# A change to a kernel

A Trainium2 kernel in Tile. Each change is traced through the code before it is run; then its result is given, and at the end why.

## The inputs

From the reference program:

~~~python
D_MODEL = 2048
BATCH = 1
SEQ = 256
DEPTH = 1
HEAD_DIM = 64
A_Q_HEADS = 12
A_KV_HEADS = 4
A_GROUP = A_Q_HEADS // A_KV_HEADS
WINDOW = 128
BLOCK = 128
B_HEADS = 12
C_HEADS = 4
C_HEAD_DIM = 128
MEM_TOKENS = 256
N_BRANCHES = 3
A_WIDTH = A_Q_HEADS * HEAD_DIM
A_KV_WIDTH = A_KV_HEADS * HEAD_DIM
B_WIDTH = B_HEADS * HEAD_DIM
C_WIDTH = C_HEADS * C_HEAD_DIM
EPS = 1e-6
NEG = -1e30
IN_SIZES = (A_WIDTH, A_KV_WIDTH, A_KV_WIDTH, A_WIDTH,
            B_WIDTH, B_WIDTH, B_WIDTH, B_WIDTH, B_HEADS,
            C_WIDTH, C_WIDTH,
            N_BRANCHES * D_MODEL)
IN_WIDTH = sum(IN_SIZES)
IN_OFFSETS = tuple(int(o) for o in np.cumsum(IN_SIZES)[:-1])
N_MEM = 256
CONV_WIDTH = D_MODEL // 2
CONV_K = 3
HG_HEADS = 8
HG_KEY_DIM = 128
HG_VAL_DIM = D_MODEL // 2 // HG_HEADS
HG_FWIDTH = HG_HEADS * HG_KEY_DIM
HG_VWIDTH = HG_HEADS * HG_VAL_DIM
HG_CHUNK = 64
LOG_TINY = 1e-30
MEM_HEADS = 4
MEM_HEAD_DIM = D_MODEL // 2 // MEM_HEADS
BRANCH_WIDTH = D_MODEL // 2
def setup_inputs(seed=0):
    out = dict(first_inputs(seed))
    for name, value in second_inputs(seed + 1).items():
        if name != "x":
            out[name + "_2"] = value
    return out
def setup_inputs(seed=0):
    import zlib
    import numpy as np
    out = dict(_drawn_inputs(seed))
    spreads = {}
    factors = {'norm_gain': 6.48,
     'mem_norm_gain': 8.0,
     'q_gain_a': 8.0,
     'k_gain_a': 8.0,
     'sinks_a': 54.904,
     'q_gain_b': 8.0,
     'k_gain_b': 8.0,
     'q_gain_c': 8.0,
     'k_gain_c': 8.0,
     'hg_norm_w_2': 200.0,
     'norm_mix_post_2': 104.276,
     'norm_mem_2': 200.0,
     'norm_ffn_pre_2': 77.742,
     'norm_ffn_post_2': 165.503,
     'conv_ffn_b_2': 200.0,
     'conv_mix_w_2': 4.508,
     'norm_mix_pre_2': 8.0,
     'mem_2': 2.878,
     'w_mem_kv_2': 2.872}
    for name, (base, spread) in spreads.items():
        noise = np.random.default_rng([zlib.crc32(name.encode()), seed]).standard_normal(out[name].shape)
        drawn = base * np.exp(spread * noise) if base else spread * noise
        out[name] = __import__('jax').numpy.asarray(drawn.astype(out[name].dtype))
    for name, factor in factors.items():
        out[name] = (out[name] * factor).astype(out[name].dtype)
    return out
~~~

## The kernel

This version passes the check below. Parts that the changes do not touch are left out, as marked.

~~~python
from contextlib import ExitStack, contextmanager
import concourse.bass as bass
import concourse.tile as tile
from concourse import mybir
from concourse._compat import with_exitstack
from concourse.masks import make_identity
F32 = mybir.dt.float32
F32R = mybir.dt.float32r
BF16 = mybir.dt.bfloat16
I8 = mybir.dt.int8
U8 = mybir.dt.uint8
AF = mybir.ActivationFunctionType
ALU = mybir.AluOpType
AX = mybir.AxisListType
P = 128
S = 256
D = 2048
NP = 8
KP = 4
UC = 256
EPS = 1e-6
NEG = -1e30
FFN = 5632
LN2_60 = 41.58883083359672
TWO_60 = float(2 ** 60)
class Kern:
    TAGS = {"h": 16, "m": 16, "ya": 8, "yb": 8, "ym": 8, "z": 8, "w": 5, "s": 3, "pt": 2, "e": 4}
    BANKS = {"u": 3, "m": 1, "a": 2, "b": 1, "o": 1}
    BOOST = 1500
    def __init__(self, ctx, tc):
        self.tc = tc
        self.nc = tc.nc
        pool = lambda name, **kw: ctx.enter_context(tc.tile_pool(name=name, bufs=1, **kw))
        self.cp = pool("const")
        self.wp = pool("weights")
        self.hp = pool("acts")
        self.pp = pool("psum", space=bass.MemoryType.PSUM)
        self.n = 0
        self.now = self.next = self.rowed = 0
        self.jobs = []
        self.exps = True
    def const(self, shape, dt=F32, name="c"):
        self.n += 1
        return self.cp.tile(shape, dt, name=f"{name}{self.n}", tag=f"{name}{self.n}")
    def t(self, tag, dt=F32, shape=None):
        self.n += 1
        return self.hp.tile(shape or [P, 2, S], dt, name=f"{tag}{self.n}", tag=tag,
                            bufs=self.TAGS[tag])
    def of(self, tag):
        return lambda dt=F32: self.t(tag, dt)
    def wide(self, tag):
        return self.t(tag, shape=[P, 2 * UC])
    def w(self):
        return self.t("w")
    def e(self, shape=None):
        return self.t("e", shape=shape or [P, S])
    def small(self, cols, name="sm", bufs=6, p=P):
        self.n += 1
        return self.hp.tile([p, cols], F32, name=f"{name}{self.n}", tag=name, bufs=bufs)
    def stat(self):
        return self.small(2, "st", 12)
    def ps(self, tag, shape=None):
        self.n += 1
        return self.pp.tile(shape or [P, 2, S], F32, name=f"{tag}{self.n}", tag=tag,
                            bufs=self.BANKS[tag])
    def first(self, boost=1):
        return self.tc.high_priority(offset=int(boost * self.BOOST))
    def exp_ln(self):
        self.tc.keep_in_program_order(
            self.nc.scalar.preload_act_table_set("natural_log_exp_and_others"))
    @contextmanager
    def in_order(self, engines):
        traced = self.nc.cur_bb.bb.instructions
        n = len(traced)
        yield
        for eng in engines:
            mine = [i for i in traced[n:] if i.engine == eng]
            for a, b in zip(mine, mine[1:]):
                self.tc.add_manual_dep(
                    b, a.name,
                    mybir.DependencyInfo(mybir.DependencyClass.NoSync, mybir.DependencyReason.DATA),
                    reason="in_order")
    def sigmoid(self, out, x):
        with self.first():
            self.nc.scalar.activation(out, x, AF.Sigmoid)
            if self.jobs or self.exps:
                self.exp_ln()
    def start(self, gen, delay=0):
        job = [self.now + delay, gen]
        self.jobs.append(job)
        if delay == 0:
            self.step(job)
        return job
    def queue(self, gen, gap=2):
        at = max(self.now + 1, self.next)
        self.next = at + gap
        return self.start(gen, at - self.now)
    def step(self, job):
        while True:
            try:
                wait = next(job[1])
            except StopIteration:
                self.jobs.remove(job)
                return
            if wait:
                job[0] = self.now + wait
                return
    def tick(self):
        self.now += 1
        for job in list(self.jobs):
            if job[0] <= self.now:
                self.step(job)
    def finish(self, jobs=None):
        while any(j in self.jobs for j in (list(self.jobs) if jobs is None else jobs)):
            self.tick()
    def piece(self, srcs, nk, cols):
        nc = self.nc
        self.n += 1
        raw, wh, wl = [
            self.wp.tile([P, KP * UC], dt, name=f"{tag}{self.n}", tag=tag, bufs=4)[:, :nk * cols]
            .rearrange("p (k c) -> p k c", k=nk)
            for tag, dt in (("raw", F32), ("wh", F32R), ("wl", F32R))]
        with self.first():
            for c0, src in srcs:
                n = src.shape[2]
                nc.sync.dma_start(out=raw[:, :, c0:c0 + n], in_=src)
            nc.scalar.copy(wh, raw)
            nc.vector.tensor_tensor(wl, raw, wh.bitcast(F32), op=ALU.subtract)
        return wh, wl
    def unit(self, W, kt, c0, acts, tok=False, perm=None, cols=UC, before=None,
             ahead=None, ready=()):
        nc = self.nc
        ps = self.ps("u")
        first, made = True, len(acts)
        for k0 in range(0, kt, KP):
            nk = min(KP, kt - k0)
            if perm is None:
                srcs = [(0, W[:, k0:k0 + nk, c0:c0 + cols])]
            else:
                srcs = [(d, W[:, k0:k0 + nk, s:s + n]) for d, s, n in perm]
            wh, wl = ready[k0 // KP] if ready else self.piece(srcs, nk, cols)
            step = nk if before is None else 2
            for j0 in range(0, nk, step):
                js = range(j0, min(nk, j0 + step))
                if before is not None:
                    while made < min(ahead((k0 + j0) // 2), kt // 2):
                        before(made)
                        made += 1
                order = [(m, j, part) for low in range(2) for m in range(2 if cols > P else 1)
                         for j in js for part in ((2,) if low else (0, 1))]
                for m, j, part in order:
                    kk = k0 + j
                    x = acts[kk // 2][part == 1][:, kk % 2, :]
                    w = wl if part == 2 else wh
                    if tok:
                        out, a, b = ps[:, m, :cols], x[:, m * P:(m + 1) * P], w[:, j, :]
                    else:
                        n = min(P, cols)
                        out, a, b = ps[:n, m, :], w[:, j, m * P:m * P + n], x
                    nc.tensor.matmul(out, lhsT=a, rhs=b, start=first,
                                     stop=kk == kt - 1 and (m, j, part) == order[-1],
                                     skip_group_check=True)
                    first = False
# ... lines 164 to 166 left out
    def rows(self, W, kt, c0, acts, done=None):
        banks = ("u", "u", "u", "a")
        ps = []
        for t in range(2):
            ps.append(self.ps(banks[self.rowed % 4], [P, 2 * UC]))
            self.rowed += 1
        held = []
        def products(t, k0, w):
            for low in range(2):
                for j in range(2):
                    hi, lo = acts[k0 // 2]
                    for x, part in ((hi, 1),) if low else ((hi, 0), (lo, 0)):
                        self.nc.tensor.matmul(
                            ps[t], lhsT=x[:, j, t * P:(t + 1) * P], rhs=w[part][:, j, :],
                            start=k0 + j + low == 0 and x is hi,
                            stop=k0 + 2 == kt and j + low == 2)
        for k0 in range(0, kt, 2):
            w = self.piece([(0, W[:, k0:k0 + 2, c0:c0 + 2 * UC])], 2, 2 * UC)
            if done is None or k0 + 8 < kt:
                for t in range(2):
                    products(t, k0, w)
            else:
                held.append((k0, w))
            if k0 + 2 < kt:
                self.tick()
        if done is not None:
            for t in range(2):
                for piece in held:
                    products(t, *piece)
                done(t, ps[t])
        return ps
    def split(self, src, alloc):
        hi, lo = alloc(F32R), alloc(F32R)
        with self.first():
            self.nc.scalar.copy(hi, src)
            self.nc.vector.tensor_tensor(lo, src, hi.bitcast(F32), op=ALU.subtract)
        return hi, lo
    def rsqrt(self, out, ms):
        t = self.stat() if out.shape[-1] <= 4 else self.t("w", shape=list(out.shape))
        self.nc.scalar.activation(out, ms, AF.Ln, bias=self.eps[:out.shape[0]])
        self.nc.vector.tensor_scalar(t, ms, EPS, None, op0=ALU.add)
        self.rsqrt_end(out, t)
    def rsqrt_end(self, out, t):
        nc = self.nc
        nc.scalar.activation(out, out, AF.Exp, scale=-0.5)
        nc.vector.tensor_tensor(t, t, out, op=ALU.mult)
        nc.vector.scalar_tensor_tensor(t, t, -0.5, out, op0=ALU.mult, op1=ALU.mult)
        nc.vector.scalar_tensor_tensor(out, t, 1.5, out, op0=ALU.add, op1=ALU.mult)
    def rs_of(self, ss, boost=1):
        nc = self.nc
        n = ss.shape[1]
        with self.first(boost):
            ms, rs = self.stat()[:, :n], self.small(2, "rs", 6)[:, :n]
            nc.vector.tensor_reduce(ms, ss, axis=AX.X, op=ALU.add)
            nc.scalar.activation(rs, ms, AF.Ln, bias=self.eps, scale=1.0 / D)
            nc.vector.tensor_scalar(ms, ms, 1.0 / D, EPS, op0=ALU.mult, op1=ALU.add)
            self.rsqrt_end(rs, ms)
        return rs
    def square(self, ss, x, t, c):
        self.n += 1
        junk = self.hp.tile([P, 2 * UC], BF16, name=f"junk{self.n}", tag="junk", bufs=2)
        self.nc.scalar.activation(junk[:, :x.shape[1]], x, AF.Square,
                                  accum_out=ss[:, t, c:c + 1])
    def squares(self, ss, x, c):
        for t in range(2):
            self.square(ss, x[t], t, c)
    def sums(self, n):
        return self.small(2 * n, "ss", 3).rearrange("p (t c) -> p t c", t=2)
    def load_rows(self, src, alloc, eng):
        nat = []
        for c in range(NP):
            x = alloc()
            eng.dma_start(out=x, in_=src[:, :, c * UC:(c + 1) * UC])
            nat.append((x[:, 0, :], x[:, 1, :]))
        return nat
    def turned(self, x, c, gain, alloc, boost=1):
        nc = self.nc
        tp = self.ps("boaa"[c % 4])
        for t in range(2):
            for f in range(2):
                nc.tensor.transpose(tp[:, f, t * P:(t + 1) * P], x[t][:, f * P:(f + 1) * P],
                                    self.ident)
        hi, lo = alloc(F32R), alloc(F32R)
        with self.first(boost):
            gcs = [gain[:, 2 * c + f:2 * c + f + 1] for f in range(2)]
            for f in range(2):
                nc.scalar.mul(hi[:, f, :], tp[:, f, :], gcs[f])
            for f in range(2):
                nc.vector.scalar_tensor_tensor(lo[:, f, :], tp[:, f, :], gcs[f],
                                               hi[:, f, :].bitcast(F32), op0=ALU.mult,
                                               op1=ALU.subtract)
        return hi, lo
    def normed(self, nat, rs, gain, allocs, out):
        for c, x in enumerate(nat):
            for t in range(2):
                self.nc.vector.tensor_scalar(x[t], x[t], rs[:, t:t + 1], None, op0=ALU.mult)
            yield 1
            out.append(self.turned(x, c, gain, allocs[c % len(allocs)]))
    def spread(self, rs, RS):
        nc = self.nc
        ps = self.ps("m", [P, S])
        for t in range(2):
            dg = self.e([P, P])
            nc.vector.tensor_scalar(dg, self.ident, rs[:, t:t + 1], None, op0=ALU.mult)
            nc.tensor.matmul(ps[:, t * P:(t + 1) * P], lhsT=self.ones, rhs=dg, start=True,
                             stop=True)
        nc.vector.tensor_copy(RS, ps)
    def head_norm(self, ps, ones, gain, tag, tick=True):
        nc = self.nc
        out = self.t(tag)
        def job():
            with self.first():
                sq = self.w()
                nc.scalar.activation(sq, ps, AF.Square)
            yield 2
            ms = self.ps("m")
            nc.tensor.matmul(ms.rearrange("p a b -> p (a b)"), lhsT=ones,
                             rhs=sq.rearrange("p a b -> p (a b)"), start=True, stop=True)
            with self.first():
                r = self.w()
                self.rsqrt(r, ms)
                nc.vector.scalar_tensor_tensor(out, ps, gain, r, op0=ALU.mult, op1=ALU.mult)
        self.start(job())
        if tick:
            self.tick()
        return out
    def gated(self, out_ps, sz, hi, lo):
        nc = self.nc
        y = self.e(list(sz.shape))
        nc.vector.tensor_tensor(y, out_ps, sz, op=ALU.mult)
        nc.scalar.copy(hi, y)
        nc.vector.tensor_tensor(lo, y, hi.bitcast(F32), op=ALU.subtract)
    def silu(self, ps, tag):
        nc = self.nc
        out = self.t(tag)
        with self.first():
            sg = self.w()
            self.sigmoid(sg, ps)
            nc.vector.tensor_tensor(out, ps, sg, op=ALU.mult)
        self.tick()
        return out
    def copied(self, ps, tag, scale=None):
        out = self.t(tag)
        with self.first():
            if scale is None:
                self.nc.scalar.copy(out, ps)
            elif isinstance(scale, float):
                self.nc.scalar.mul(out, ps, scale)
            else:
                for t in range(2):
                    self.nc.scalar.mul(out[:, t, :], ps[:, t, :], scale[:, t:t + 1])
        self.tick()
        return out
    def windowed_pt(self, s):
        nc = self.nc
        tp = self.ps("b", [P, 3 * P])
        for i in range(3):
            nc.tensor.transpose(tp[:, i * P:(i + 1) * P], s[:, i * P:(i + 1) * P], self.ident)
        pt = self.t("pt", shape=[P, 3 * P])
        nc.vector.tensor_copy(pt, tp)
        return pt
    def softmax(self, sc):
        nc = self.nc
        m = self.stat()
        nc.vector.tensor_reduce(m, sc, axis=AX.X, op=ALU.max, negate=True)
        p = self.t("s")
        den = self.stat()
        for t in range(2):
            nc.scalar.activation(p[:, t, :], sc[:, t, :], AF.Exp, bias=m[:, t:t + 1],
                                 accum_out=den[:, t:t + 1])
        r = self.stat()
        nc.vector.reciprocal(r, den)
        for t in range(2):
            nc.vector.tensor_scalar(p[:, t, :], p[:, t, :], r[:, t:t + 1], None, op0=ALU.mult)
        return p
    def full_pt(self, p):
        nc = self.nc
        tp = self.ps("b")
        for k in range(2):
            for t in range(2):
                nc.tensor.transpose(tp[:, k, t * P:(t + 1) * P], p[:, t, k * P:(k + 1) * P],
                                    self.ident)
        pt = self.t("pt")
        nc.vector.tensor_copy(pt, tp)
        return pt
@with_exitstack
def body(ctx, tc, ins, out, dbg=None):
    nc = tc.nc
    K = Kern(ctx, tc)
# ... lines 356 to 359 left out
    tok = lambda v: v[0].rearrange("(t p) d -> p t d", p=P)
    rows = lambda v: v.rearrange("o (r c) -> (o r) c", c=P)
    rows3 = lambda v: v.rearrange("o j (r c) -> (o j r) c", c=P)
    nc.scalar.preload_act_table_set("natural_log_exp_and_others")
    K.eps = K.const([P, 1], name="eps")
    nc.vector.memset(K.eps, EPS)
    K.ident = K.const([P, P], name="ident")
    with tc.high_priority():
        make_identity(nc, K.ident)
    def columns(parts, name, eng, bank="b", tag="e"):
        raw = K.t(tag, shape=[P, P])
        n = sum(src.shape[0] for src in parts)
        res = K.const([P, n], name=name)
        n = 0
        for src in parts:
            nr, w = src.shape
            for i in range(P // w):
                eng.dma_start(out=raw[n:n + nr, i * w:(i + 1) * w], in_=src)
            n += nr
        def turn():
            tp = K.ps(bank, [P, P])
            nc.tensor.transpose(tp[:, :n], raw[:n, :], K.ident[:n, :n])
            nc.vector.tensor_copy(res, tp[:, :n])
        return res, turn
    with tc.high_priority(offset=2 * K.BOOST):
        g_mem, turn = columns([rows(a["mem_norm_gain"])], "v0", nc.scalar, "m")
        turn()
    ones = K.ones = K.const([P, P], name="ones")
    nc.vector.memset(ones, 1.0)
    ones_h = K.const([P, P], name="onesh")
    nc.vector.memset(ones_h, 1.0 / P)
    ones_b = K.const([P, P], name="onesb")
    nc.vector.memset(ones_b, 0.0)
    for i in range(2):
        nc.vector.memset(ones_b[i * 64:(i + 1) * 64, i * 64:(i + 1) * 64], 1.0 / 64)
    w_in = kview(a["w_in"][0])
    wm = kview(a["w_mem_kv"][0])
    mem = []
    def load_mem():
        with K.first():
            c, x = len(mem), K.t("ya")
            nc.sync.dma_start(out=x, in_=tok(a["mem"])[:, :, c * UC:(c + 1) * UC])
            mem.append((x[:, 0, :], x[:, 1, :]))
    memh = []
    def turn_mem(c):
        while len(mem) < min(NP, c + 2):
            load_mem()
        memh.append(K.turned(mem[c], c, g_mem, K.of("m"), 2))
    def raw_keys(ps):
        t = K.w()
        with K.first():
            nc.scalar.copy(t, ps)
        return t
    ENG = mybir.EngineType
    load_mem()
    with K.in_order([ENG.Activation, ENG.DVE]):
        turn_mem(0)
        turn_mem(1)
        mk_ps = K.unit(wm, 16, 0, memh, before=turn_mem, ahead=lambda g: g + 4)
    mk = [raw_keys(mk_ps)]
    last = [i for i in nc.cur_bb.bb.instructions if i.engine == ENG.Activation][-1]
    xn = K.load_rows(tok(a["x"]), K.of("ym"), nc.sync)
    v1, turn_v1 = columns([rows(a["norm_gain"]), rows(a["norm_mix_pre_2"]), rows(a["norm_mem_2"]),
                  rows(a["norm_ffn_pre_2"]), rows(a["hg_lower_bounds_2"]), rows(a["hg_norm_w_2"]),
                  a["q_gain_a"], a["k_gain_a"], a["q_gain_b"], a["k_gain_b"], a["q_gain_c"],
                  a["k_gain_c"], rows3(a["conv_mix_w_2"])], "v1", nc.gpsimd)
    g_x, g_mix, g_mem2, g_ffn = [v1[:, 16 * i:16 * i + 16] for i in range(4)]
    lbT, hgw, hgain, conv_mix = v1[:, 64:72], v1[:, 72:80], v1[:, 80:86], v1[:, 86:110]
    hx = []
    rs_of = {}
    def first_norms():
        ss = K.sums(NP)
        for c in range(NP):
            with K.first(0.92), tc.issue_after(last):
                K.squares(ss, xn[c], c)
            if c % 4 == 3:
                yield 1
# ... lines 437 to 451 left out
    K.finish()
    hg_q = K.const([P, 3], name="hgq")
    for i, f in enumerate((0.125, 0.125, float(P ** -0.5))):
        nc.vector.tensor_scalar(col(hg_q, i), col(hgain, 2 * i), f, None, op0=ALU.mult)
    sinks = K.const([P, 12], name="sink")
    nc.gpsimd.dma_start(out=sinks, in_=a["sinks_a"][0].partition_broadcast(P))
    bfor = K.const([12, 1], name="bfor")
    nc.gpsimd.dma_start(out=bfor, in_=a["b_forget"].rearrange("o h -> h o"))
    cw = a["conv_ffn_w_2"]
    v2, turn_v2 = columns([rows(cw[:, 0, :]), rows(cw[:, 1, :])], "v2", nc.gpsimd, tag="ya")
    v3, turn_v3 = columns([rows(cw[:, 2, :]), rows(a["conv_ffn_b_2"])], "v3", nc.gpsimd,
                          tag="ya")
    yh = {}
    def causal_probs(s, nm, dx):
        den = K.stat()
        for t, sl in ((0, slice(0, P)), (1, slice(P, 3 * P))):
            nc.scalar.activation(s[:, sl], s[:, sl], AF.Exp, bias=nm[:, t:t + 1],
                                 accum_out=den[:, t:t + 1])
        if dx is not None:
            e = K.stat()
            nc.scalar.activation(e, nm, AF.Exp, bias=dx)
            nc.vector.tensor_tensor(den, den, e, op=ALU.add)
        r = K.stat()
        nc.vector.reciprocal(r, den)
        for t, sl in ((0, slice(0, P)), (1, slice(P, 3 * P))):
            nc.vector.tensor_scalar(s[:, sl], s[:, sl], r[:, t:t + 1], None, op0=ALU.mult)
    def causal_pv(h, pt, pv, vpad):
        nc.tensor.matmul(pv, lhsT=vpad[:, 0, :], rhs=pt[:, :S], start=h % 2 == 0, stop=False,
                         skip_group_check=True)
        nc.tensor.matmul(pv[:, P:], lhsT=vpad[:, 1, :], rhs=pt[:, S:], start=False,
                         stop=h % 2 == 1, skip_group_check=True)
    def scores(sc, q, k):
        nc.tensor.matmul(sc[:, :P], lhsT=q[:, :P], rhs=k[:, :P], start=True, stop=True)
        nc.tensor.matmul(sc[:, P:], lhsT=q[:, P:], rhs=k, start=True, stop=True)
    def gate_y(pv, u, sz, name):
        if u % 2 == 0:
            yh.setdefault(name, []).append((K.t("y" + name, F32R), K.t("y" + name, F32R)))
        hi, lo = yh[name][-1]
        K.gated(pv, sz[u // 2][:, u % 2, :], hi[:, u % 2, :], lo[:, u % 2, :])
    vpads = []
    for i in range(2):
        t = K.t("yb", shape=[P, 2, 2, P])
        nc.gpsimd.memset(t, 0.0)
        vpads += [t[:, 0], t[:, 1]]
    def pad_v(h, src, c0):
        half = h % 2
        t = vpads[(h // 2 % 2) * 2 + half]
        nc.gpsimd.tensor_copy(t[:, :, half * 64:half * 64 + 64], src[:, :, c0:c0 + 64])
        return t
    OB = 2048
# ... lines 502 to 505 left out
    ps = K.unit(w_in, 16, 5120, hx, cols=12)
    z = K.e([12, S])
    nc.scalar.activation(z, ps[:12, 0, :], AF.Identity, bias=bfor)
    def neg_log1p_exp(out, x):
        nc.scalar.activation(out, x, AF.Exp, scale=-1.0)
        nc.scalar.activation(out, out, AF.Ln, bias=1.0)
    az = K.e([12, S])
    nc.vector.scalar_tensor_tensor(az, z, -1.0, z, op0=ALU.mult, op1=ALU.max)
    neg_log1p_exp(az, az)
    lf = K.e([12, S])
    nc.vector.scalar_tensor_tensor(lf, z, 0.0, az, op0=ALU.min, op1=ALU.subtract)
    cum = K.e([12, S])
    one12 = K.e([12, S])
    nc.vector.memset(one12, 1.0)
    nc.vector.tensor_tensor_scan(cum, one12, lf, 0.0, op0=ALU.mult, op1=ALU.add)
    cT = K.const([P, 2, 12], name="cT")
    scratch = tc.dram_tile([12, S], F32, name="cum_scratch")
    nc.gpsimd.dma_start(out=scratch, in_=cum)
    def turn_cum():
        yield 4
        cT_ps = K.ps("b", [P, 2, 12])
        for t in range(2):
            nc.tensor.transpose(cT_ps[:, t, :], cum[:, t * P:(t + 1) * P], K.ident[:12, :12])
        nc.vector.tensor_copy(cT, cT_ps)
        yield 2
        turn_v2()
        yield 2
        turn_v3()
# ... lines 534 to 536 left out
    PROBS = 4
    def head_b(h):
        u = h // 2
        cb = K.e()
        nc.gpsimd.dma_start(out=cb, in_=scratch[h].partition_broadcast(P))
        vp = pad_v(h, vb[h // 4], (h % 4) * 64)
        yield 1
        sl = slice(h % 2 * 64, h % 2 * 64 + 64)
        sc = K.ps("a", [P, 3 * P])
        scores(sc, qb[u // 2][sl, u % 2, :], kb[u // 2][sl, u % 2, :])
        s = K.t("s", shape=[P, 3 * P])
        nc.vector.scalar_tensor_tensor(s[:, :P], sc[:, :P], cT[:, 0, h:h + 1], cb[:, :P],
                                       op0=ALU.add, op1=ALU.subtract)
        nc.vector.scalar_tensor_tensor(s[:, P:], sc[:, P:], cT[:, 1, h:h + 1], cb,
                                       op0=ALU.add, op1=ALU.subtract)
        for b in (0, 2):
            nc.gpsimd.affine_select(out=s[:, b * P:(b + 1) * P], in_=s[:, b * P:(b + 1) * P],
                                    pattern=[[-1, P]], compare_op=ALU.is_ge, fill=NEG, base=0,
                                    channel_multiplier=1)
        nm = K.stat()
        nc.vector.tensor_reduce(nm[:, 0:1], s[:, :P], axis=AX.X, op=ALU.max, negate=True)
        nc.vector.tensor_reduce(nm[:, 1:2], s[:, P:], axis=AX.X, op=ALU.max, negate=True)
# ... lines 559 to 567 left out
    for c in range(3):
        qb.append(K.head_norm(K.unit(w_in, 16, OB + c * UC, hx), ones_b, col(hg_q, 1), "m"))
        if c == 0:
            mk[0] = K.head_norm(mk[0], ones_h, col(hgain, 5), "ym", tick=False)
# ... lines 572 to 578 left out
    tiles = [(6 * (t // 3) + t % 3, 6 * (t // 3) + t % 3 + 3) for t in range(6)]
# ... lines 580 to 592 left out
        bias = K.e([P, 2, P])
# ... lines 594 to 636 left out
    def query_a(c):
        perm = [(m * P + i * 64, tiles[2 * c + m][i] * 64, 64) for m in range(2) for i in range(2)]
        qa.append(K.head_norm(K.unit(w_in, 16, 0, hx, perm=perm), ones_b, col(hg_q, 0), "m"))
    def gate_a(c):
        za.append(K.silu(K.unit(w_in, 16, 1280 + c * UC, hx), "z"))
    qa, za, qc, zc = [], [], [], []
    ka = K.head_norm(K.unit(w_in, 16, 768, hx), ones_b, col(hgain, 1), "m")
    va = K.copied(K.unit(w_in, 16, 1024, hx, tok=True), "m")
    query_a(0)
# ... lines 646 to 654 left out
    for c in range(2):
        ps = K.unit(w_in, 16, 5132 + c * UC, hx)
        qc.append(K.head_norm(ps, ones_h, col(hg_q, 2), "m"))
        zc.append(K.silu(K.unit(w_in, 16, 5644 + c * UC, hx), "z"))
        for h in range(2 * c, 2 * c + 2):
            K.queue(head_c(h))
    def merge(gates, branches, hx):
        merged = []
        def gate(i, c):
            W, c0 = gates[i]
            g = K.unit(W, 16, c0 + c * UC, hx)
            sg = K.w()
            K.sigmoid(sg, g)
            K.tick()
            return sg
        K.exps = False
        for c in range(NP):
            acc = None
            if c == 0:
                sgs = [gate(i, c) for i in range(3)]
                K.finish()
            for i, (Wb, kt, ys) in enumerate(branches):
                sg = sgs[i] if c == 0 else gate(i, c)
                u = K.unit(Wb, kt, c * UC, ys())
                with K.first():
                    if acc is None:
                        acc = K.w()
                        nc.vector.tensor_tensor(acc, u, sg, op=ALU.mult)
                    else:
                        nc.vector.tensor_tensor(sg, u, sg, op=ALU.mult)
                        nc.vector.tensor_tensor(acc, acc, sg, op=ALU.add)
                K.tick()
            merged.append(K.split(acc, K.of("m")))
        K.exps = True
# ... lines 689 to 707 left out
    for c in range(NP // 2):
# ... lines 709 to 712 left out
        ps = K.rows(wo, 16, 2 * c * UC, merged)
# ... lines 714 to 717 left out
        for t in range(2):
            nc.gpsimd.dma_start(out=x1[:, t, cs], in_=y[t])
        K.squares(ss, y, c)
        nat += halves(y)
# ... lines 722 to 729 left out
    K.finish([x_job])
    lb = K.const([P, 8], name="lb")
    t0 = K.const([P, 8], name="lbt")
    nc.vector.tensor_tensor(t0, lbT, lbT, op=ALU.subtract)
    nc.scalar.activation(t0, t0, AF.Exp)
    nc.vector.reciprocal(lb, t0)
    nc.vector.tensor_tensor(t0, t0, lb, op=ALU.mult)
    nc.vector.tensor_tensor(lb, t0, t0, op=ALU.subtract)
    nc.vector.tensor_scalar(lb, lb, 0.0, 1.0, op0=ALU.max, op1=ALU.min)
    oml = K.const([P, 8], name="oml")
    nc.vector.tensor_scalar(oml, lb, -1.0, 1.0, op0=ALU.mult, op1=ALU.add)
    llb = K.const([P, 8], name="llb")
    nc.vector.tensor_scalar(llb, lb, 1e-30, None, op0=ALU.add)
    nc.scalar.activation(llb, llb, AF.Ln, scale=TWO_60)
    nc.vector.tensor_scalar(llb, llb, LN2_60, None, op0=ALU.subtract)
    l1m = K.const([P, 8], name="l1m")
    nc.vector.tensor_scalar(l1m, oml, 2.0 ** -63, None, op0=ALU.max)
    nc.scalar.activation(l1m, l1m, AF.Ln)
    levels = (128, 64, 32, 16, 8, 4, 2, 1)
    masks = {}
    mt = K.e([P, P])
    for L in levels[1:]:
        m8 = K.const([P, P // 2], I8, name="mask")
        nc.gpsimd.memset(mt, 1.0)
        v = mt.rearrange("p (b l) -> p b l", l=2 * L)
        nb = P // (2 * L)
        nc.gpsimd.affine_select(out=v, in_=v, pattern=[[-2 * L, nb], [0, 2 * L]],
                                compare_op=ALU.is_ge, fill=0.0, base=0, channel_multiplier=1)
        nc.gpsimd.affine_select(out=v, in_=v, pattern=[[2 * L, nb], [0, 2 * L]],
                                compare_op=ALU.is_gt, fill=0.0, base=L, channel_multiplier=-1)
        nc.gpsimd.tensor_copy(m8.rearrange("p (b l) -> p b l", l=L), v[:, :, L:])
        masks[L] = m8.bitcast(U8)
    diagonal = K.ident.bitcast(mybir.dt.int32)
    reset = K.t("m")
    nc.gpsimd.memset(reset, 1.0)
    nc.gpsimd.memset(reset.rearrange("p a (c l) -> p (a c) l", l=64)[:, :, 0:1], 0.0)
    st = [K.t("m", shape=[P, 3 * P]) for _ in range(2)]
    for t in st:
        nc.gpsimd.memset(t, 0.0)
    qks = [K.t("m") for _ in range(3)]
    for t in qks:
        nc.gpsimd.memset(t, 0.0)
    yb2 = []
    OF, OQ, OV, OG = 4096, 3072, 5120, 6144
    def forget(f_ps, c):
        az, ls, lf = K.w(), K.w(), K.w()
        kk, b = K.t("z"), K.t("z")
        nc.scalar.activation(az, f_ps, AF.Abs)
        neg_log1p_exp(az, az)
        nc.vector.scalar_tensor_tensor(ls, f_ps, 0.0, az, op0=ALU.min, op1=ALU.subtract)
        nc.vector.tensor_tensor(kk, ls, f_ps, op=ALU.subtract)
        nc.scalar.activation(kk, kk, AF.Exp)
        for j in range(2):
            h = 2 * c + j
            nc.vector.tensor_scalar(kk[:, j, :], kk[:, j, :], col(oml, h), 1e-30, op0=ALU.mult,
                                    op1=ALU.subtract)
            nc.vector.tensor_scalar(ls[:, j, :], ls[:, j, :], col(l1m, h), None, op0=ALU.add)
            nc.vector.tensor_scalar(lf[:, j, :], ls[:, j, :], col(llb, h), None, op0=ALU.max)
            nc.vector.scalar_tensor_tensor(ls[:, j, :], ls[:, j, :], col(llb, h), lf[:, j, :],
                                           op0=ALU.min, op1=ALU.subtract)
        nc.scalar.activation(ls, ls, AF.Exp)
        nc.scalar.activation(ls, ls, AF.Ln, bias=1.0)
        nc.vector.tensor_tensor(lf, lf, ls, op=ALU.add)
        flat = lambda t: t.rearrange("p a s -> p (a s)")
        nc.vector.tensor_tensor_scan(flat(b), flat(reset), flat(lf), 0.0, op0=ALU.mult, op1=ALU.add)
        return kk, b
    def hgrn(c, b, q, kk, v, sgate, hi, lo):
        for j in range(2):
            h = 2 * c + j
            bj, qj, kj = b[:, j, :], q[:, j, :], kk[:, j, :]
            stt = st[j]
            sd = stt.rearrange("p (a b) -> p a b", a=3)
            diag = sd[:, 0::2, :]
            qk = K.t("pt", shape=[P, S])
            nc.vector.tensor_tensor(qk, qj, kj, op=ALU.mult)
            ends = K.small(4, "ends", 2)
            nc.vector.tensor_copy(ends, bj[:, 63::64])
            def scaled(i):
                L = levels[i]
                nd = K.t("s", shape=[P, S])
                if L == 128:
                    nc.vector.tensor_scalar(nd[:, 0:64], bj[:, 0:64], ends[:, 0:1], -1.0,
                                            op0=ALU.subtract, op1=ALU.mult)
                    nc.vector.tensor_scalar(nd[:, 0:64], nd[:, 0:64], ends[:, 1:2], None,
                                            op0=ALU.add)
                    nc.vector.tensor_scalar(nd[:, 64:128], bj[:, 64:128], ends[:, 1:2], -1.0,
                                            op0=ALU.subtract, op1=ALU.mult)
                    nc.vector.tensor_copy(nd[:, 128:192], bj[:, 128:192])
                    nc.vector.tensor_scalar(nd[:, 192:256], bj[:, 192:256], ends[:, 2:3], None,
                                            op0=ALU.add)
                else:
                    nb = S // (2 * L)
                    bv = bj.rearrange("p (b e l) -> p b e l", b=nb, e=2)
                    nv = nd.rearrange("p (b e l) -> p b e l", b=nb, e=2)
                    mid = bv[:, :, 0, L - 1:L].broadcast_to([P, nb, L])
                    nc.gpsimd.tensor_tensor(nv[:, :, 0, :], mid, bv[:, :, 0, :], op=ALU.subtract)
                    if L == 64:
                        nc.vector.tensor_copy(nv[:, :, 1, :], bv[:, :, 1, :])
                    else:
                        nc.vector.tensor_tensor(nv[:, :, 1, :], bv[:, :, 1, :], mid,
                                                op=ALU.subtract)
                nc.scalar.activation(nd, nd, AF.Exp)
                qs, ks = qks[i % 3][:, 0, :], qks[i % 3][:, 1, :]
                half = lambda t, e: t.rearrange("p (b e l) -> p b e l", e=2, l=L)[:, :, e, :]
                nc.vector.tensor_tensor(qs[:, :P].rearrange("p (b l) -> p b l", l=L),
                                        half(qj, 1), half(nd, 1), op=ALU.mult)
                nc.gpsimd.tensor_tensor(half(ks, 0), half(kj, 0), half(nd, 0), op=ALU.mult)
            def level(i):
                L = levels[i]
                qs, ks = qks[i % 3][:, 0, :], qks[i % 3][:, 1, :]
                if L == 128:
                    sp = K.ps("a", [P, P])
                    nc.tensor.matmul(sp, lhsT=ks[:, :P], rhs=qs[:, :P], start=True, stop=True)
                    nc.scalar.copy(sd[:, 1, :], sp)
                    return
                nb = P // (2 * L)
                sp = K.ps("a", [P, 2, P // 2])
                for t in range(2):
                    nc.tensor.matmul(sp[:, t, :], lhsT=ks[:, t * P:(t + 1) * P],
                                     rhs=qs[:, t * 64:(t + 1) * 64], start=True, stop=True)
                right = diag.rearrange("p t (b e l) -> p t b e l", e=2, l=L)[:, :, :, 1, :]
                mask = masks[L].rearrange("p (b l) -> p b l", l=L)
                nc.vector.copy_predicated(right, mask.unsqueeze(1).broadcast_to([P, 2, nb, L]),
                                          sp.rearrange("p t (b l) -> p t b l", l=L))
            scaled(0)
            yield 1
            dp = K.ps("a", [P, 2, P])
            nc.tensor.matmul(dp.rearrange("p a b -> p (a b)"), lhsT=ones, rhs=qk, start=True,
                             stop=True)
            nc.vector.copy_predicated(diag, diagonal.unsqueeze(1).broadcast_to([P, 2, P]), dp)
            scaled(1)
            yield 1
            for i in range(len(levels)):
                level(i)
                if i + 2 < len(levels):
                    scaled(i + 2)
                yield 1
            o = K.ps("o", [P, S])
            vs = slice(j * P, (j + 1) * P)
            nc.tensor.matmul(o, lhsT=v[:, 0, vs], rhs=stt[:, :S], start=True, stop=False,
                             skip_group_check=True)
            nc.tensor.matmul(o[:, P:], lhsT=v[:, 1, vs], rhs=stt[:, S:], start=False, stop=True,
                             skip_group_check=True)
            sq = K.e()
            nc.scalar.activation(sq, o, AF.Square)
            yield 1
            ms = K.ps("m", [P, S])
            nc.tensor.matmul(ms, lhsT=ones_h, rhs=sq, start=True, stop=True)
            K.rsqrt(sq, ms)
            nc.vector.scalar_tensor_tensor(sq, o, col(hgw, h), sq, op0=ALU.mult, op1=ALU.mult)
            K.gated(sq, sgate[:, j, :], hi[:, j, :], lo[:, j, :])
    def hgrn_pair(c):
        f_ps = K.unit(w2, 16, OF + c * UC, hx)
        with K.first():
            kk, b = forget(f_ps, c)
        K.tick()
        q_ps = K.unit(w2, 16, OQ + c * UC, hx)
        with K.first():
            sg, q = K.w(), K.t("z")
            K.sigmoid(sg, q_ps)
            nc.vector.scalar_tensor_tensor(q, q_ps, float(P ** -0.5), sg, op0=ALU.mult,
                                           op1=ALU.mult)
        K.tick()
        v = K.copied(K.unit(w2, 16, OV + c * UC, hx, tok=True), "z")
        sgate = K.silu(K.unit(w2, 16, OG + c * UC, hx), "m")
        hi, lo = K.t("yb", F32R), K.t("yb", F32R)
        yb2.append((hi, lo))
        last = max([j[0] for j in hg_jobs if j in K.jobs] + [K.now]) - K.now
        hg_jobs.append(K.start(chain(hgrn(c, b, q, kk, v, sgate, hi, lo)), last + 1))
    hg_jobs = []
    running = []
    def chain(gen):
        running.append(gen)
        while running[0] is not gen:
            yield 1
        yield from gen
        running.pop(0)
    def conv3(src, dst, taps, bias):
        if bias is None:
            nc.scalar.mul(dst, src, taps[2])
        else:
            nc.scalar.activation(dst, src, AF.Identity, scale=taps[2], bias=bias)
        for d, w in ((1, taps[1]), (2, taps[0])):
            nc.vector.scalar_tensor_tensor(dst[:, d:], src[:, :S - d], w, dst[:, d:],
                                           op0=ALU.mult, op1=ALU.add)
    ya2 = []
    def conv_pair(c):
        cc = K.unit(w2, 16, 1024 + c * UC, hx)
        u, y = K.w(), K.w()
        with K.first():
            nc.scalar.copy(u, cc)
        K.tick()
        cv = K.unit(w2, 16, 2048 + c * UC, hx)
# ... lines 923 to 934 left out
    def head_m(h, q):
        sc = K.ps("a")
        for t in range(2):
            for k in range(2):
                nc.tensor.matmul(sc[:, t, :], lhsT=q[:, k, t * P:(t + 1) * P], rhs=mk2[h][:, k, :],
                                 start=k == 0, stop=k == 1)
        p = K.softmax(sc)
# ... lines 942 to 945 left out
        for d in range(2):
            for k in range(2):
                nc.tensor.matmul(o[:, d, :], lhsT=mv2[h][:, k, d * P:(d + 1) * P], rhs=pt[:, k, :],
                                 start=k == 0, stop=k == 1)
        ym2.append(K.split(o, K.of("ym")))
# ... lines 951 to 965 left out
    def post_gain(src, cs):
        t = K.wide("s")
        nc.gpsimd.dma_start(out=t, in_=src[0, cs].partition_broadcast(P))
        return t
    wo2 = kview(a["w_out_2"][0])
# ... lines 971 to 979 left out
        ps = K.rows(wo2, 16, 2 * c * UC, merged)
# ... lines 981 to 990 left out
    ready = [up_piece(k) for k in range(0, 12, KP)]
    rs = K.rs_of(ss)
    x2 = tc.dram_tile([P, 2, D], F32, name="x2_scratch")
    ss = K.sums(NP)
    hx = []
    def add(c):
        with K.first():
            for t in range(2):
                nc.vector.scalar_tensor_tensor(mix[c][t], mix[c][t], rs[:, t:t + 1], x1r[c][t],
                                               op0=ALU.mult, op1=ALU.add)
        for t in range(2):
            nc.gpsimd.dma_start(out=x2[:, t, c * UC:(c + 1) * UC], in_=mix[c][t])
    def residual(c):
        if c + 1 < NP:
            add(c + 1)
        if c == 2:
            ready.append(up_piece(12))
        hx.append(K.turned(mix[c], c, g_ffn, K.of("h")))
        if c > 1:
            K.squares(ss, mix[c - 2], c - 2)
    RS = K.small(S, "RS", 1)
    RSb = RS.unsqueeze(1).broadcast_to([P, 2, S])
    act = []
    for c in range(FFN // UC):
        if c == 0:
            with K.in_order([ENG.Activation, ENG.DVE]):
                add(0)
                gp = K.unit(wu, 16, 0, hx, before=residual, ahead=lambda g: g + 3 if g else 2,
                            ready=ready)
                for i in (2, 1):
                    K.squares(ss, mix[-i], NP - i)
            rs2 = K.rs_of(ss)
        else:
            gp = K.unit(wu, 16, c * UC, hx)
            with K.first():
# ... lines 1026 to 1028 left out
        with K.first():
# ... lines 1030 to 1037 left out
            nc.scalar.activation(y, y, AF.Gelu_apprx_tanh)
            nc.gpsimd.tensor_tensor(y, y, RSb, op=ALU.mult)
            nc.vector.tensor_tensor(y, vp, y, op=ALU.mult)
            act.append(K.split(y, K.of(("ya", "yb", "ym", "m", "m", "z")[c // 4])))
# ... lines 1042 to 1045 left out
    def finish(t, ps):
        with K.first():
            K.square(ss, ps, t, NP // 2 - 1)
            rs = K.rs_of(ss[:, t:t + 1, :])
            nc.vector.tensor_tensor(fo[-1][t], ps, gr, op=ALU.mult)
        for c in range(NP // 2):
            nc.vector.scalar_tensor_tensor(fo[c][t], fo[c][t], rs, xr[c][t], op0=ALU.mult,
                                           op1=ALU.add)
            nc.sync.dma_start(out=tok(out)[:, t, 2 * c * UC:2 * (c + 1) * UC], in_=fo[c][t])
# ... lines 1055 to 1062 left out
        ps = K.rows(wd, FFN // P, 2 * c * UC, act, finish if last else None)
# ... lines 1064 to 1068 left out
_INS = ["x", "mem", "norm_gain", "mem_norm_gain", "w_in", "b_forget", "q_gain_a", "k_gain_a",
# ... lines 1070 to 1074 left out
def kernel(**inputs):
# ... lines 1076 to 1080 left out
    for name in _INS:
        arr = _np.ascontiguousarray(inputs[name])
        arrays[f"in_{name}"] = arr
        args[name] = nc.dram_tensor(f"in_{name}", arr.shape, F32, kind="ExternalInput").ap()
    out = nc.dram_tensor("out_0", (1, S, D), F32, kind="ExternalOutput").ap()
# ... lines 1086 to 1090 left out
~~~

## The check

Each version is built for the chip and then run in the instruction-level simulator with its race detector on. The run must end, and the outputs must be finite and agree with the reference within bounds. A version can fail by a data race, a semaphore race, a deadlock, NaN or inf, wrong values, a read of memory that it has not written, or a refusal by the build. The simulator fills memory that was never written with NaN and refuses most reads of bytes that still belong to an earlier tile. Tile gives a tile its slot at its first write; tiles of one tag take their slots in the order in which the code first writes them, while other ready work may be reordered; a deadlock over slots is found when the kernel is built. The race detector takes semaphore waits and drains, with what follows from them, as order. Queue order serves between TensorE's matmuls and transposes, except in the row-tile case below; on another engine it does not order a compute instruction's write after an earlier compute instruction's read, whatever the distance. It also counts as data races, when nothing orders them, two engines on one PSUM bank and 32-partition quadrant, reads included; two matmuls from different row tiles of one tiling mode into one bank and quadrant; and two Pool instructions in which different Q7 cores both read or both write the same 16 partitions, the cores being counted from each operand's start partition. A wait on an engine's compute instruction covers its earlier compute instructions. Most reads of SBUF or PSUM bytes last written under another tensor's name are refused, padding included.

## Change 1, to the kernel above

~~~diff
--- before.py
+++ after.py
@@ -267,8 +267,9 @@
         ps = self.ps("m", [P, S])
         for t in range(2):
             dg = self.e([P, P])
-            nc.vector.tensor_scalar(dg, self.ident, rs[:, t:t + 1], None, op0=ALU.mult)
-            nc.tensor.matmul(ps[:, t * P:(t + 1) * P], lhsT=self.ones, rhs=dg, start=True,
+            nc.vector.tensor_scalar(dg, self.ident, rs[:, t:t + 1], float(P), op0=ALU.mult,
+                                    op1=ALU.mult)
+            nc.tensor.matmul(ps[:, t * P:(t + 1) * P], lhsT=self.mean, rhs=dg, start=True,
                              stop=True)
         nc.vector.tensor_copy(RS, ps)
     def head_norm(self, ps, ones, gain, tag, tick=True):
@@ -276,12 +277,16 @@
         out = self.t(tag)
         def job():
             with self.first():
-                sq = self.w()
+                sq, hi = self.w(), self.t("w", F32R)
                 nc.scalar.activation(sq, ps, AF.Square)
+                nc.scalar.copy(hi, sq)
+                lo = sq.bitcast(F32R)
+                nc.gpsimd.tensor_tensor(lo, sq, hi.bitcast(F32), op=ALU.subtract)
             yield 2
             ms = self.ps("m")
-            nc.tensor.matmul(ms.rearrange("p a b -> p (a b)"), lhsT=ones,
-                             rhs=sq.rearrange("p a b -> p (a b)"), start=True, stop=True)
+            for i, part in enumerate((hi, lo)):
+                nc.tensor.matmul(ms.rearrange("p a b -> p (a b)"), lhsT=ones,
+                                 rhs=part.rearrange("p a b -> p (a b)"), start=i == 0, stop=i == 1)
             with self.first():
                 r = self.w()
                 self.rsqrt(r, ms)
@@ -384,14 +389,16 @@
     with tc.high_priority(offset=2 * K.BOOST):
         g_mem, turn = columns([rows(a["mem_norm_gain"])], "v0", nc.scalar, "m")
         turn()
-    ones = K.ones = K.const([P, P], name="ones")
-    nc.vector.memset(ones, 1.0)
-    ones_h = K.const([P, P], name="onesh")
-    nc.vector.memset(ones_h, 1.0 / P)
-    ones_b = K.const([P, P], name="onesb")
-    nc.vector.memset(ones_b, 0.0)
+    ones_h, ones_b = [K.const([P, P], F32R, name="ones") for _ in range(2)]
+    K.mean = ones_h.bitcast(F32)
+    t = K.e([P, P])
+    nc.vector.memset(t, 1.0 / P)
+    nc.vector.tensor_copy(ones_h, t)
+    t = K.e([P, P])
+    nc.vector.memset(t, 0.0)
     for i in range(2):
-        nc.vector.memset(ones_b[i * 64:(i + 1) * 64, i * 64:(i + 1) * 64], 1.0 / 64)
+        nc.vector.memset(t[i * 64:(i + 1) * 64, i * 64:(i + 1) * 64], 1.0 / 64)
+    nc.vector.tensor_copy(ones_b, t)
     w_in = kview(a["w_in"][0])
     wm = kview(a["w_mem_kv"][0])
     mem = []
@@ -801,7 +808,7 @@
             sd = stt.rearrange("p (a b) -> p a b", a=3)
             diag = sd[:, 0::2, :]
             qk = K.t("pt", shape=[P, S])
-            nc.vector.tensor_tensor(qk, qj, kj, op=ALU.mult)
+            nc.vector.scalar_tensor_tensor(qk, qj, float(P), kj, op0=ALU.mult, op1=ALU.mult)
             ends = K.small(4, "ends", 2)
             nc.vector.tensor_copy(ends, bj[:, 63::64])
             def scaled(i):
@@ -854,7 +861,7 @@
             scaled(0)
             yield 1
             dp = K.ps("a", [P, 2, P])
-            nc.tensor.matmul(dp.rearrange("p a b -> p (a b)"), lhsT=ones, rhs=qk, start=True,
+            nc.tensor.matmul(dp.rearrange("p a b -> p (a b)"), lhsT=K.mean, rhs=qk, start=True,
                              stop=True)
             nc.vector.copy_predicated(diag, diagonal.unsqueeze(1).broadcast_to([P, 2, P]), dp)
             scaled(1)
@@ -874,7 +881,7 @@
             nc.scalar.activation(sq, o, AF.Square)
             yield 1
             ms = K.ps("m", [P, S])
-            nc.tensor.matmul(ms, lhsT=ones_h, rhs=sq, start=True, stop=True)
+            nc.tensor.matmul(ms, lhsT=K.mean, rhs=sq, start=True, stop=True)
             K.rsqrt(sq, ms)
             nc.vector.scalar_tensor_tensor(sq, o, col(hgw, h), sq, op0=ALU.mult, op1=ALU.mult)
             K.gated(sq, sgate[:, j, :], hi[:, j, :], lo[:, j, :])
~~~

### Trace

1. The hunks, in order.
 - `spread`: `dg` (tag "e") gains a second multiply by 128.0, and lhsT becomes `self.mean`. Bank tag "m".
 - `head_norm`: `sq` and a new F32R tile `hi` (tag "w", 5 slots). `lo` is `sq` viewed as F32R and is written in place by Pool. Two matmuls accumulate into `ms`.
 - Constants: `ones` and `K.ones` go. `ones_h` and `ones_b` become F32R consts filled from two "e" tiles. `K.mean` is the F32 view of `ones_h`.
 - `hgrn`: `qk` gains a factor 128 (tag "pt"). `dp` and the last `ms` use `K.mean`.

2. Spread values. `dg` holds rs·128 on the diagonal and 0 elsewhere. `K.mean` is 1/128 everywhere, so each product is rs·128/128. Both factors are powers of two and therefore exact. The immediate beside a [P,1] pointer has the same form as `col(oml, h), 1e-30`. `dg` and `K.mean` are both F32, so the operands match.

3. Who writes `K.mean`? `nc.vector.tensor_copy(ones_h, t)` writes all 128x128 elements of the same const tile before `spread` or `hgrn` is traced. 1/128 survives any mantissa rounding. A bitcast keeps the tensor's name, as `hi.bitcast(F32)` does. The two consts made in the comprehension get different `n`, hence different names and tags, and so do not share a slot.

4. Who writes `ones_b`? `memset(t, 0.0)` covers 128 columns. Then i=0 writes rows 0:64, columns 0:64, and i=1 writes rows 64:128, columns 64:128, with 1/64. The copy takes the whole tile. These are VectorE instructions on one tile, and tile dependencies order them. The start partitions are 0 and 64, as in the old memsets.

5. Do the "e" tiles block? Tag "e" has 4 slots. At this point v0's `raw` has been read by `turn()`, and each `t` is released after its copy. At most three slots are taken, and no release needs a later "e" tile. The rebinding of `t` in `body` disturbs no printed closure, because `raw_keys`, `pad_v` and the loops bind their own.

6. Is `ones` still used? The printed uses are `dp` and `spread`, both replaced. In `head_norm`, `ones` is a parameter, passed `ones_b` or `ones_h`. Parts of `head_a`, `head_c`, `head_m` and `merge` are left out and cannot be checked for the name.

7. `head_norm` data flow. ScalarE writes `sq` from `ps`, then `hi` as rounded `sq`. Pool computes `lo` = sq - hi over `sq`. Does Pool touch PSUM? No, `sq` and `hi` are both SBUF tiles. Is the in-place write sound? Input and output are the same pattern, element for element. The `hi` copy reads `sq` before Pool overwrites it, and that write after read crosses engines. Tile records it on the tile `sq` and emits a semaphore wait. The subtraction also needs `hi`, so it follows the copy by data alone.

8. Does the matmul see legal operands? lhsT is F32R and rhs is F32R for both parts, with N = 512, one bank. `hi` comes from an F32R-output instruction. `lo` is last written by an F32R-output instruction, though into a tile declared F32 whose first writer, the Square, put out F32. If a build rule demanded rounding from every writer of the tile, this would fail; if it looks at the last writer or the view, it passes. The printed lines do not decide this, and the Trainium skill does not say. Every byte read as F32R is written as F32R by Pool.

9. Accumulation. i=0 has start=True, stop=False; i=1 has start=False, stop=True. Both cover the full 128 x 512 region. The Trainium skill's PSUM page states that the first matmul clears the bank's bits and the next adds where bits are set, so `ms` = mean(hi) + mean(lo). No other group lives in the single "m" bank.

10. Precision. `hi` plus a rounded residual keeps about twice the mantissa of one rounded value, and the weights are exact. The loss is near fp32 level, the same scheme as `split`. `rsqrt` then reads `ms` as before.

11. Slots of "w", the tight place. Per job, the first writes are `sq`, `hi`, then after the yield `r` and rsqrt's `t`. At c == 0 of the qb loop, `mk[0]` sits in one slot as `raw_keys`. The qb job takes two, and the mk job (`tick=False`) two more: mk, sq0, hi0, sqm, him = 5 of 5.

12. Can r0 get a slot? Its `ms` matmul needs only sq0, hi0 and the free "m" bank. After it sq0 and hi0 are released, and r0 and t0 take those. Once the output multiply is done, r0, t0 and the "m" bank are all free. The mk job then does the same with sqm and him, and its multiply frees `mk`.

13. Would the next `head_norm` job's tiles sq1 and hi1 come before r0? If no tick falls within `unit`, the order is that job's sq1 and hi1, then r0: sq1 and hi1 would take the freed pair, ms0 would hold the only "m" bank, r0 would have no slot, and the mk matmul would wait for "m". That would be a deadlock. Whether `unit` ticks lies in its left-out tail. `rows` ticks between pieces, and delays such as `yield 4` in `turn_cum` suit several ticks per unit. With a tick per piece, job 0 resumes inside the next unit before sq1. The printed lines do not close this fully.

14. Later overlap. Without `mk`, two pending jobs hold 4 slots, and the older one's matmul frees two before its r and t. `silu` adds one `sg`, freed by its own multiply. In `merge`, three gates hold three slots, but units and `K.finish()` come between the last `head_norm` and the fourth demand.

15. `hgrn`. qj·128·kj times 1/128 gives the same sum, and 128 is exact short of overflow, which gated keys do not approach. `scalar_tensor_tensor` with an immediate is used elsewhere. The norm `ms` pairs F32 `sq` with F32 `K.mean`.

16. Weighing. Values, bank use and ordering close. The riskiest access is the Pool write of `lo` over `sq`, closed by the tracked dependency on `hi` and by the matmul's wait. What stays open is a slot deadlock around `mk[0]` if `unit` does not tick, and a build rule on the F32 first writer of `lo`. Neither is shown to strike, so the forecast is a pass with moderate confidence.

Verdict before the run: it passes the check (chance of passing: 66 in 100).

### Result

The version deadlocked.

~~~text
DeadlockException: Deadlock detected!
Tile h915_9394 (needed by I-9395, InstDMACopy from kernel.py::239) is waiting for a slot of tag 'h' of pool 'acts' (bufs=16); all of that tag's slots are held by h108_663, h109_664, h112_706, h113_707, h117_750, h118_751, h121_793, h122_794, h125_836, h126_837, h129_879, h130_880, h133_895, h134_896, h137_911, h138_912.
Tile w179_1210 (needed by I-1212, InstTensorScalarPtr from kernel.py::207) is waiting for a slot of tag 'w' of pool 'acts' (bufs=5); all of that tag's slots are held by w173_1170, w174_1171, w178_1209, w47_318, w96_546.
Tile m182_1251 (needed by I-1252, InstMatmult from kernel.py::288) is waiting for a slot of tag 'm' of pool 'psum' (bufs=1); all of that tag's slots are held by m177_1206.
Tile wh203_1424 (needed by I-1427, InstTensorCopy from kernel.py::127) is waiting for a slot of tag 'wh' of pool 'weights' (bufs=4); all of that tag's slots are held by wh185_1264, wh186_1294, wh195_1340, wh199_1382.
Tile raw209_1546 (needed by I-1549, InstDMACopy from kernel.py::126) is waiting for a slot of tag 'raw' of pool 'weights' (bufs=4); all of that tag's slots are held by raw203_1423, raw204_1453, raw207_1486, raw208_1516.
If the tiles on a line above must be live at the same time, raise bufs= for their tag or give some of them another tag.
  line 1093, in kernel: with tile.TileContext(nc) as tc:
~~~

## Trying a fix

In the message `w179_1210` is `t` of `rsqrt`: it waits at I-1212 for one of five "w" slots. `m182_1251`, a later `head_norm` matmul, waits for `m177_1206`, whose reader is that `rsqrt`. Instruction numbers from the holders fit this order: `w178` is `r` of the first qb job, `w173` and `w174` are `sq` and `hi` of the mk job started by `tick=False`. `w47` is the raw `mk[0]`; `w96` is likely a second raw key tile, left out. So 2 raw + 2 + `r` fill five and `t` is the sixth; the mk pair cannot go before its matmul, which needs bank "m". The old code took one tile there, five in all. `self.t("w", F32R)` set it off. Step 11 counted only one raw tile. One repair is to take `hi` out of "w". The idle `out` can hold it at no cost in space; more `bufs` would cost 2 KiB per partition.

~~~diff
--- before.py
+++ after.py
@@ -278,5 +278,5 @@
         def job():
             with self.first():
-                sq, hi = self.w(), self.t("w", F32R)
+                sq, hi = self.w(), out.bitcast(F32R)
                 nc.scalar.activation(sq, ps, AF.Square)
                 nc.scalar.copy(hi, sq)
~~~

Each job again takes one "w" tile before its yield and two after it, so the count at the deadlock is five of five. The final multiply overwrites `hi` only after both matmuls, through `ms`. New risks: `out` claims its "m" or "ym" slot earlier, and both F32R operands now lie in tiles that F32 instructions also write, which a build rule hidden by the deadlock may refuse. Neither looks probable, so a pass is favoured. Chance of passing: 73 in 100.

The patched version was refused by the build.

~~~text
DOES NOT COMPILE: [INTERNAL_ERROR] [NCC_INLA001] Unhandled exception with message: === BIR verification failed ===
Reason: Instruction output is consumed by FP32r matmult I-1205 but is not rounded to FP32r
Instruction: I-1215
Opcode: TensorScalarPtr
Instruction Source: (TensorScalarPtr: I-1215)Source Kernel "kernel:"File "kernel.py",line 293
Output index: 0
Argument AP:
Access Pattern: [[512,128],[1,512]]
Offset: 0
Memory Location: {m168_1159}@SB<0,120480>(128x2048)#Internal DebugInfo: <m168_1159||[128, 2, 256]>
[cut]
~~~

### A second try, on top of the first

The slot deadlock is gone, but the first patch fell short: its operand view brought a fault of its own, and the original change holds the same slip. The message says that I-1215, the float32 multiply into `out` (`m168_1159`, line 293), is not rounded to FP32r although matmult I-1205 reads that location as FP32r. The rule therefore counts a writer that comes after the matmul. By it the Square into `sq`, read as `lo`, would be refused too, the point that step 8 left open. A repair must give `hi` and `lo` F32R tiles of their own without a sixth "w" slot. `out` can hold the float32 square and later `r`, never being an F32R operand. Then a job takes `hi` and `lo`, later only `t`: at the old jam 2 raw tiles, the mk pair and `t` make five.

~~~diff
--- before.py
+++ after.py
@@ -278,9 +278,8 @@
         def job():
             with self.first():
-                sq, hi = self.w(), out.bitcast(F32R)
-                nc.scalar.activation(sq, ps, AF.Square)
-                nc.scalar.copy(hi, sq)
-                lo = sq.bitcast(F32R)
-                nc.gpsimd.tensor_tensor(lo, sq, hi.bitcast(F32), op=ALU.subtract)
+                hi, lo = self.t("w", F32R), self.t("w", F32R)
+                nc.scalar.activation(out, ps, AF.Square)
+                nc.scalar.copy(hi, out)
+                nc.gpsimd.tensor_tensor(lo, out, hi.bitcast(F32), op=ALU.subtract)
             yield 2
             ms = self.ps("m")
@@ -289,7 +288,6 @@
                                  rhs=part.rearrange("p a b -> p (a b)"), start=i == 0, stop=i == 1)
             with self.first():
-                r = self.w()
-                self.rsqrt(r, ms)
-                nc.vector.scalar_tensor_tensor(out, ps, gain, r, op0=ALU.mult, op1=ALU.mult)
+                self.rsqrt(out, ms)
+                nc.vector.scalar_tensor_tensor(out, ps, gain, out, op0=ALU.mult, op1=ALU.mult)
         self.start(job())
         if tick:
~~~

Every writer of `hi` and `lo` now puts out F32R, and `out` is only used as float32. The last multiply reads and writes `out` element for element, as the norm in `hgrn` does with `sq`. `Ln` overwrites the square only after `ms`, hence after both readers. Risks: five "w" slots are filled exactly, with left-out users unseen, and the build must accept a Pool subtraction as rounding. The count closes where it jammed, so a pass is likely. Chance of passing: 79 in 100.

The patched version passed the check.

The patched version, not run on a chip, cures the deadlock and keeps the two-part sum. Its pass accepts the Pool subtraction as rounding. "the Square into `sq`, read as `lo`, would be refused too" is not shown: the refusal named a writer after the matmul. The second raw tile, `w96`, rests on left-out lines. Given up is the later first write of `out`: its slot is now taken before the yield.

## Why change 1 failed

One rule decides the deadlock, and a second decided the refusal of the first repair; change 1 itself never got as far as the second. From the check's text: a tile gets its slot at its first write, and tiles of one tag are first written in code order. Before the change, one "w" tile per job ahead of the yield left room for `t`. From the refusal: a tile that a matmul reads as FP32r may not also be written unrounded by a multiply such as I-1215, even after that matmul. Before the change, `head_norm` had float32 operands only, and `split` gave each part its own F32R tile.

On a chip. The build stops while the instructions are being ordered, so no program exists and nothing reaches a chip.

The trace in hindsight. Steps 11 and 12 went wrong. Step 11 took `mk[0]` for the only raw key tile. `raw_keys` is a helper filling the list `mk`, and `C_WIDTH` = 4·128 = 512 against `UC` = 256 suggests two key units. With two tiles in "w", `him` must wait for a slot of the first job, so step 12's "r0 and t0 take those" fails: `him` takes one, `r0` the other.

Step 13 looked at a like circle of bank and slots but tied it to `unit` not ticking. The ids fit ticks inside the unit, and the deadlock came anyway. Step 14's "Without `mk`" passed over the second raw tile, and step 16 repeated the misplaced condition.

Step 8 saw that a float32 writer might be refused and left it open. The refusal struck such a writer, though in `out` and after the matmul, so the early Square into `sq` was not itself tested. The patched version gives `hi` and `lo` F32R tiles of their own and avoids the question.

To carry over. When a change adds a tile to a job that later takes more tiles of the same tag while holding a bank or slot that the next job needs, count every long-lived holder of the tag, sizing lists such as `mk` from the widths. Then hand out slots in first-write order, with the next job's tiles ahead of this job's late ones where the code writes them first. Give each F32R matmul operand a tile that only rounding instructions write.
